# A change to a kernel

A Trainium2 kernel in Tile. Each change is traced through the code before it is run; then its result is given, and at the end why.

## The inputs

From the reference program:

~~~python
D_MODEL = 1024
BATCH = 1
SEQ = 2048
DEPTH = 1
GRID_W = 64
CTX_LEN = 256
HG_DK = 128
HG_HEADS = (D_MODEL // 2) // HG_DK
HG_DV = (D_MODEL // 2) // HG_HEADS
HG_WIDTH = HG_HEADS * HG_DV
RET_HEADS = 4
RET_DK = (D_MODEL // 2) // RET_HEADS
RET_DV = RET_DK
RET_WIDTH = RET_HEADS * RET_DV
MIX_WIDTH = HG_WIDTH + RET_WIDTH
CHUNK = 64
D_FF = ((8 * D_MODEL // 3 + 127) // 128) * 128
CONV_W = 3
ROPE_THETA = 10000.0
EPS = 1e-6
IN_SIZES = (HG_HEADS * HG_DK, HG_WIDTH, HG_HEADS * HG_DK, HG_HEADS * HG_DK, HG_WIDTH,
            RET_HEADS * RET_DK, RET_HEADS * RET_DK, RET_WIDTH, RET_WIDTH)
IN_WIDTH = sum(IN_SIZES)
IN_OFFSETS = tuple(sum(IN_SIZES[:i + 1]) for i in range(len(IN_SIZES) - 1))
kernel_name = 'hymba_hgrn2_retention_convffn_dit_block'
_drawn_inputs = setup_inputs
def setup_inputs(seed: int = 0) -> dict:
    key = jax.random.key(seed)
    ks = jax.random.split(key, 19)
    f32 = jnp.float32
    def nrm(k, shape, s):
        return jax.random.normal(k, shape, f32) * s
    x = nrm(ks[0], (BATCH, SEQ, D_MODEL), 1.0)
    c = nrm(ks[1], (BATCH, D_MODEL), 1.0)
    ctx = nrm(ks[2], (BATCH, CTX_LEN, D_MODEL), 1.0)
    c_ctx = nrm(ks[3], (D_MODEL,), 1.0)
    w_mod = nrm(ks[4], (DEPTH, D_MODEL, 6 * D_MODEL), 0.5 * D_MODEL ** -0.5)
    b_mod = nrm(ks[5], (DEPTH, 6 * D_MODEL), 0.02)
    norm1_g = 1.0 + nrm(ks[6], (DEPTH, D_MODEL), 0.02)
    w_in = nrm(ks[7], (DEPTH, D_MODEL, IN_WIDTH), D_MODEL ** -0.5)
    hgrn_lb = nrm(ks[8], (2, DEPTH + 1, HG_HEADS * HG_DK), 0.1)
    hgrn_norm_g = 1.0 + nrm(ks[9], (DEPTH, HG_WIDTH), 0.02)
    base = jnp.log(2.0 ** (5.0 + jnp.arange(RET_HEADS, dtype=f32)) - 1.0)
    ret_decay = base + nrm(ks[10], (DEPTH, 2, RET_HEADS), 0.01)
    ret_norm_g = 1.0 + nrm(ks[11], (DEPTH, RET_WIDTH), 0.02)
    w_out = nrm(ks[12], (DEPTH, MIX_WIDTH, D_MODEL), MIX_WIDTH ** -0.5)
    norm2_g = 1.0 + nrm(ks[13], (DEPTH, D_MODEL), 0.02)
    w_up = nrm(ks[14], (DEPTH, D_MODEL, 2 * D_FF), D_MODEL ** -0.5)
    conv_w = nrm(ks[15], (DEPTH, CONV_W, D_FF), CONV_W ** -0.5)
    conv_b = nrm(ks[16], (DEPTH, D_FF), 0.01)
    w_down = nrm(ks[17], (DEPTH, D_FF, D_MODEL), D_FF ** -0.5)
    final_g = 1.0 + nrm(ks[18], (D_MODEL,), 0.02)
    return {'x': x, 'c': c, 'ctx': ctx, 'c_ctx': c_ctx, 'w_mod': w_mod, 'b_mod': b_mod,
            'norm1_g': norm1_g, 'w_in': w_in, 'hgrn_lb': hgrn_lb, 'hgrn_norm_g': hgrn_norm_g,
            'ret_decay': ret_decay, 'ret_norm_g': ret_norm_g, 'w_out': w_out, 'norm2_g': norm2_g,
            'w_up': w_up, 'conv_w': conv_w, 'conv_b': conv_b, 'w_down': w_down, 'final_g': final_g}
def setup_inputs(seed=0):
    import zlib
    import numpy as np
    out = dict(_drawn_inputs(seed))
    spreads = {}
    factors = {'ctx': 3.39,
     'c_ctx': 3.307,
     'norm1_g': 5.401,
     'hgrn_lb': 3.385,
     'hgrn_norm_g': 8.0,
     'ret_norm_g': 8.0,
     'norm2_g': 8.0,
     'conv_b': 8.0,
     'final_g': 2.899}
    for name, (base, spread) in spreads.items():
        noise = np.random.default_rng([zlib.crc32(name.encode()), seed]).standard_normal(out[name].shape)
        drawn = base * np.exp(spread * noise) if base else spread * noise
        out[name] = __import__('jax').numpy.asarray(drawn.astype(out[name].dtype))
    for name, factor in factors.items():
        out[name] = (out[name] * factor).astype(out[name].dtype)
    return out
~~~

## The kernel

This version passes the check below. Parts that the changes do not touch are left out, as marked.

~~~python
from contextlib import ExitStack
from itertools import chain
import numpy as np
import concourse.bass as bass
import concourse.tile as tile
from concourse import mybir
F32 = mybir.dt.float32
F16 = mybir.dt.float16
BF16 = mybir.dt.bfloat16
I32 = mybir.dt.int32
U8 = mybir.dt.uint8
AF = mybir.ActivationFunctionType
ALU = mybir.AluOpType
PSUM = bass.MemoryType.PSUM
P = 128
SEQ = 2048
D = 1024
KT = D // P
G = 512
NG = SEQ // G
CT = 256
NH = 4
FF = 2816
NF = FF // P
NJ = NF // 2
NIN = 4608
EPS = 1e-6
WR = 2
KL = 3
B = 32
LEVELS = (1, 2, 4, 8, 16, 32, 64)
V_N1, V_N2, V_LB, V_HN, V_RN, V_BM = 0, 8, 16, 32, 36, 40
NV = 88
KEPT = ("K0", "K1", "Q0", "Q1", "FG", "KTt", "ou0")
BANKS = dict(pj=3, sc=2, tu=3)
BUFS = dict(z=14, vg=7, q=4, wr=2, xs=3, Kl=KL, A=2, gate=NG + 1)
H = G // 2
RING = 10
SEQUENCE = 0, 1, 5, 6, 4, 3, 2
def view(t, off, dims):
    return bass.AP(t.tensor, t.offset + off, [t.ap[0]] + dims)
class Kern:
    def __init__(self, ctx, tc, I, out, dbg=None):
        self.ctx, self.tc, self.nc, self.I, self.out = ctx, tc, tc.nc, I, out
        self.dbg = dbg or {}
        self.mixp = {}
        self.nkq, self.todo, self.loaded = 0, [], []
    def dump(self, name, ap):
        if name in self.dbg:
            self.nc.sync.dma_start(self.dbg[name], ap)
    def rstd(self, pool, ssq, n, count):
        nc = self.nc
        v, y, t = (self.wp.tile([P, 4], F32, tag=f"rs_{a}", bufs=1 + (a == "y"), name="rs_" + a)[:, :n] for a in "vyt")
        nc.gpsimd.tensor_scalar(v, ssq, 1.0 / count, EPS, ALU.mult, ALU.add)
        nc.gpsimd.tensor_tensor(y, v, self.mhalf[:, :n], ALU.pow)
        nc.gpsimd.tensor_tensor(t, y, y, ALU.mult)
        nc.gpsimd.tensor_tensor(t, t, v, ALU.mult)
        nc.gpsimd.tensor_scalar(t, t, -0.5, 1.5, ALU.mult, ALU.add)
        nc.gpsimd.tensor_tensor(y, y, t, ALU.mult)
        return y
    def ps(self, tag, shape, name):
        return self.psum.tile(shape, F32, tag=tag, bufs=BANKS[tag], name=name)
    def mm3(self, ps, lhs, rhs, start, stop):
        mm = self.nc.tensor.matmul
        mm(ps, lhs(0), rhs(0), start=start, stop=False, skip_group_check=True)
        mm(ps, lhs(0), rhs(1), start=False, stop=False, skip_group_check=True)
        mm(ps, lhs(1), rhs(0), start=False, stop=stop, skip_group_check=True)
    def pow2(self, pool, src, n, name):
        nc = self.nc
        t = self.wp.tile([P, n], F32, tag="p2t", bufs=2, name="p2t")
        i = pool.tile([P, n], F32, tag=name + "i", bufs=1, name="p2i")
        s = pool.tile([P, n], F32, tag=name + "s", bufs=2, name="p2s")
        ti = t.bitcast(I32)
        nc.vector.tensor_scalar(ti, src.bitcast(I32), 1, None, ALU.logical_shift_right)
        nc.vector.tensor_scalar(ti, ti, (127 << 22) + (1 << 23), None, ALU.add)
        nc.vector.tensor_scalar(ti, ti, 0x7F800000, None, ALU.bitwise_and)
        nc.vector.tensor_scalar(i, t, 2.0 ** -15, None, ALU.mult)
        nc.vector.tensor_scalar(s.bitcast(I32), i.bitcast(I32), -1, 254 << 23, ALU.mult, ALU.add)
        return s, i
    def allsum(self, cols, tag="tu"):
        o = self.ps(tag, [P, 1], "allsum")
        n = cols.shape[-1]
        for i in range(n):
            self.nc.tensor.matmul(o, self.onesq, cols[:, i:i + 1], start=i == 0, stop=i == n - 1, skip_group_check=True)
        return o
    def allmax(self, col, tag="tu"):
        row = self.ps(tag, [1, P], "row")
        self.nc.tensor.matmul(row, col, self.ident, start=True, stop=True, skip_group_check=True)
        m = self.wp.tile([1, 1], F32, tag="allmax", bufs=2, name="allmax")
        self.nc.vector.tensor_reduce(m, row, mybir.AxisListType.X, ALU.max)
        o = self.ps(tag, [P, 1], "allmax")
        self.nc.tensor.matmul(o, view(self.ones[0:1], 0, [[0, P]]), m, start=True, stop=True, skip_group_check=True)
        return o
    def setup(self):
        nc, tc, ctx, I = self.nc, self.tc, self.ctx, self.I
        self.psum = ctx.enter_context(tc.tile_pool(name="psum", bufs=1, space=PSUM))
        self.cp = cp = ctx.enter_context(tc.tile_pool(name="const", bufs=1))
        self.wp = ctx.enter_context(tc.tile_pool(name="weights", bufs=1))
        self.kp = ctx.enter_context(tc.tile_pool(name="kept", bufs=1))
        dp = ctx.enter_context(tc.tile_pool(name="dram", bufs=1, space=bass.MemoryType.DRAM))
        self.mixd = [dp.tile([P, SEQ], F32, name=f"mixd{k}") for k in range(KT)]
        self.x1d = [dp.tile([P, D], F32, name=f"x1d{i}") for i in range(SEQ // P)]
        self.actd = [[dp.tile([P, NJ, 2, G], F16, name=f"actd{m}{t}") for t in range(2)] for m in range(7)]
        self.wdd = {m: dp.tile([P, NJ, G], F32, name=f"wdd{m}") for m in (3, 4, 5, 6)}
        self.mixctx = ExitStack()
        self.mp = self.mixctx.enter_context(tc.tile_pool(name="mix", bufs=1))
        self.ep = ep = self.mixctx.enter_context(tc.tile_pool(name="early", bufs=1, side="right"))
        self.hxd = [[dp.tile([P, 4, 2, H], F16, name=f"hxd{g}{m}") for m in range(7)] for g in range(NG)]
        self.hc = [ep.tile([P, 4, 2, P], F16, name=f"hc{m}") for m in range(7)]
        self.X = {}
        self.ident = cp.tile([P, P], F32, name="ident")
        self.masks = ep.tile([P, 5 * B], U8, name="masks")
        self.mhalf = cp.tile([P, 4], F32, name="mhalf")
        nc.gpsimd.memset(self.mhalf, -0.5)
        self.ones = cp.tile([P, 1], F32, name="ones")
        nc.gpsimd.memset(self.ones, 1.0)
        self.onesq = view(self.ones, 0, [[0, P]])
        self.dqx = cp.tile([P, 2], F32, name="dqx")
        self.xx = cp.tile([P, 1], F32, name="xx")
        self.sv = cp.tile([P, NV], F32, name="sv")
        self.cw = cp.tile([P, 4 * NF], F32, name="cw")
        self.modT = cp.tile([P, 2, 48], F32, name="modT")
        self.ssqB = cp.tile([P, NH, NG], F32, name="ssqB")
        self.lb = ep.tile([P, 2, NH], F32, name="lb")
        self.omlb = ep.tile([P, 2, NH], F32, name="omlb")
        self.silc = ep.tile([P, KT], F32, name="silc")
        self.silb = self.mp.tile([P, KT, B], F32, tag="Tb", bufs=1, name="silb")
        nc.vector.memset(self.silb, 0.0)
        self.sel = ep.tile([P, 2], F32, name="sel")
        mp = self.mp
        sc = mp.tile([2 * KT, P], F32, tag="Kl", bufs=KL, name="s_c")
        q = nc.gpsimd
        nc.scalar.dma_start(sc[0:8], I["c"].rearrange("o (a p) -> (o a) p", p=P))
        nc.scalar.dma_start(sc[8:16], I["c_ctx"].rearrange("(a p) -> a p", p=P))
        nc.sync.dma_start(self.ident, I["ident"])
        self.W0, self.items0 = self.head_weights(0)
        self.mod_loads()
        s2 = mp.tile([NV, P], F32, tag="Kl", bufs=KL, name="s2")
        for v, n, src in ((V_BM, 48, I["b_mod"].rearrange("o (a p) -> (o a) p", p=P)),
                          (V_N1, 8, I["norm1_g"].rearrange("o (a p) -> (o a) p", p=P)),
                          (V_LB, 16, I["hgrn_lb"].rearrange("d l (a p) -> (d l a) p", p=P)),
                          (V_N2, 8, I["norm2_g"].rearrange("o (a p) -> (o a) p", p=P)),
                          (V_HN, 4, I["hgrn_norm_g"].rearrange("o (a p) -> (o a) p", p=P)),
                          (V_RN, 4, I["ret_norm_g"].rearrange("o (a p) -> (o a) p", p=P))):
            q.dma_start(s2[v:v + n], src)
        s1 = mp.tile([4 * NF, P], F32, tag="Kl", bufs=KL, name="s1")
        q.dma_start(s1[:3 * NF], I["conv_w"].rearrange("o j (a p) -> (o j a) p", p=P))
        q.dma_start(s1[3 * NF:], I["conv_b"].rearrange("o (a p) -> (o a) p", p=P))
        p0 = self.ps("tu", [P, P], "p0")
        nc.tensor.transpose(p0[:, :16], sc, self.ident[:16, :16])
        cc = p0[:, :16].rearrange("p (d k) -> p k d", d=2)
        si = self.silb[:, :, :2]
        nc.scalar.activation(si, cc, AF.Sigmoid)
        nc.vector.tensor_tensor(si, si, cc, ALU.mult)
        nc.vector.tensor_copy(self.silc, self.silb[:, :, 0])
        nc.vector.tensor_reduce(self.sel, view(self.ident, 0, [[1, 2], [B, P // B]]), mybir.AxisListType.X, ALU.add)
        self.smalls = s2, s1
    def small_vectors(self):
        nc = self.nc
        s2, s1 = self.smalls
        p2 = self.ps("tu", [P, P], "p2")
        nc.tensor.transpose(p2[:, :NV], s2, self.ident[:NV, :NV])
        nc.vector.tensor_copy(self.sv[:, :NV], p2[:, :NV])
        p1 = self.ps("tu", [P, P], "p1")
        nc.tensor.transpose(p1[:, :4 * NF], s1, self.ident[:4 * NF, :4 * NF])
        nc.vector.tensor_copy(self.cw, p1[:, :4 * NF])
        mf = self.mp.tile([P, 5 * B], F32, tag="Kl", bufs=KL, name="mf")
        nc.gpsimd.dma_start(mf, self.I["masks"])
        nc.vector.tensor_copy(self.masks, mf)
    def lower_bounds(self):
        nc = self.nc
        a = view(self.sv, V_LB, [[8, 2], [1, 4]])
        b = view(self.sv, V_LB + 4, [[8, 2], [1, 4]])
        tmp = self.mp.tile([P, 24], F32, tag="Tb", bufs=1, name="tmp")
        m = tmp[:, 0:8].rearrange("p (d h) -> p d h", d=2)
        e = tmp[:, 8:24].rearrange("p (s d h) -> p s d h", s=2, d=2)
        nc.vector.tensor_tensor(m, a, b, ALU.max)
# ... lines 178 to 197 left out
    def mod_loads(self):
# ... lines 199 to 201 left out
        for j4, places in ((2, ("hx",) * 4), (3, ("hx",) * 4), (0, KEPT[:4]), (1, ("FG", "KTt", "ou0", "ou1"))):
# ... lines 203 to 206 left out
            if j4 == 3:
                place = [h.rearrange("p k a t -> p (k a t)").bitcast(F32) for h in self.hc]
                place.append(self.slot_tile([P, G], F32, "qs", "x3"))
                self.x3 = self.load_rows(NG - 1, place)
# ... lines 211 to 254 left out
    def slot_tile(self, shape, dt, tag, name):
        if tag == "hx":
            return self.ep.tile(shape, dt, tag=tag, bufs=RING, name=name)
        pool = self.wp if tag in ("z", "vg", "q", "wr") else self.kp if tag in KEPT else self.fp if tag[0] in "xy" else self.mp
        return pool.tile(shape, dt, tag=tag, bufs=BUFS.get(tag, 1), name=name)
    def modulation(self, cpool, pool, gain, sc, sh, dqcol, room=1.0):
# ... lines 261 to 280 left out
        s, i = self.pow2(self.wp, self.allmax(q[:, 0:1]), 1, "w")
# ... lines 282 to 286 left out
    def load_rows(self, g, place):
        src = self.I["ctx"][0] if g is None else self.I["x"][0, g * G:(g + 1) * G]
# ... lines 289 to 293 left out
    def norm_rows(self, g, xn):
        nc = self.nc
        nt = len(xn)
        if g == NG - 1:
            self.junk = self.mp.tile([P, 512], F16, tag="qf3", bufs=1, name="junk")
        sq = self.mp.tile([P, 4, 2], F32, tag="sq8", bufs=2, name="sq8")
        for i in range(nt):
            for h in range(2):
                if g == NG - 1 or h or g in (None, 0):
# ... lines 303 to 305 left out
        ssq = self.mp.tile([P, 4], F32, tag="ssq", bufs=2, name="ssq")
        nc.vector.tensor_tensor(ssq[:, :nt], sq[:, :nt, 0], sq[:, :nt, 1], ALU.add)
        r = self.rstd(self.mp, ssq[:, :nt], nt, D)
# ... lines 309 to 320 left out
    def first_blocks(self, g, xn, places, bank, early=0):
        nc = self.nc
        n = len(xn) * P // 2
        which = int(g is None)
        X = self.hc if g is None else [None] * 7
        if g is not None:
            self.X[g] = X
        def pair(m, k, v, eng):
            if X[m] is None:
# ... lines 330 to 332 left out
            if k == 3 and g is not None:
# ... lines 334 to 418 left out
    def unit(self, mm, shape, banks, temps, evac, lin=(None, None), first=False):
        nc = self.nc
        add = nc.vector.tensor_tensor
# ... lines 422 to 454 left out
        def kept(o, ps, f):
            if lin[f] is None:
# ... lines 457 to 484 left out
    def whole(self, c, s):
        if s is None:
            return c
        self.last = self.nc.vector.tensor_tensor(s, c, s, ALU.add)
        return s
    def scaled(self, o, c, s, dq):
        if s is None:
# ... lines 492 to 502 left out
    def fm(self, W, X, n):
        def mm(ps, m, start, stop=True, w=None):
            w = W[m if w is None else w]
# ... lines 506 to 508 left out
    def tm(self, W, X, n):
        def mm(ps, m, start, stop=True, w=None):
            w = W[m if w is None else w]
# ... lines 512 to 543 left out
    def scales(self, total, dqx, tag):
        nc, kp = self.nc, self.kp
        s, i = self.pow2(self.wp, total, 1, "w")
# ... lines 547 to 549 left out
        if dqx is None:
# ... lines 551 to 554 left out
    def head_weights(self, h):
        if h < NH:
            want = [("z", "z", (1024 + h * P, 1536 + h * P)), ("q", "q", (h * P,)), ("vg", "vg", (512 + h * P, 2048 + h * P))]
        else:
            o = (h - NH) * P
            want = [("z", "z", (3072 + o, 2560 + o))]
            vg = (3584 + o, 4096 + o)
            want += [("vg", "vg", vg)] if h < 2 * NH - 1 else [("v", "vg", vg[:1]), ("g", "vg", vg[1:])]
# ... lines 563 to 565 left out
        for nm, tag, cols in want:
# ... lines 567 to 571 left out
            def start(nm=nm, tag=tag, raws=raws, st=st):
                n = len(raws)
                w = [self.slot_tile([P, 2, 4, P], F16, tag, "w_" + nm) for _ in range(7 if n == 2 else 2)]
                ssq = self.kp.tile([P, n], F32, tag=f"ssqw{n}", bufs=2, name="ssqw")
                for i, r in enumerate(raws):
                    junk = w[5 + i if n == 2 else 1].rearrange("p a k t -> p (a k t)")
                    nc.scalar.activation(junk, r.rearrange("p k t -> p (k t)"), AF.Square, scale=4.0 if n == 2 else 1.0,
                                         accum_out=ssq[:, i:i + 1])
                s, neg, dq = self.scales(self.allsum(ssq), self.dqx[:, 0:1] if h else None, "dq" + nm)
# ... lines 581 to 655 left out
    def gate_tile(self):
        return self.mp.tile([P, G], F32, tag="gate", bufs=NG + 1, name="gate")
# ... lines 658 to 751 left out
            S2 = KTt[:, 0, c] if c else pool.tile([P, P], F32, tag="S1", bufs=2, name="Sb")
            nc.vector.scalar_tensor_tensor(S2, Sb, T128[:, 1, c:c + 1], ub[:, c], ALU.mult, ALU.add)
            Sb = S2
            yield
        st["Sb"] = Sb
        opart = ou[:, 0].rearrange("p (c t) -> p c t", t=P)
        nc.scalar.copy(opart, op)
        st["grp"][g] = dict(qf=qf, Uf=Uf, T128=T128, op=opart, gate=gate)
    def slot_tiles(self, slot):
        return (self.slot_tile([P, 2, G], F32, f"ou{slot}", "ou"),
                self.mp.tile([P, G], F32, tag=f"qf{slot}", bufs=1, name="qf"))
    def fwd_state(self, pool, st, r, tag):
        nc = self.nc
        o2 = self.ps("tu", [P, 4, P], "o2")
        Sf = st["Sf"]
        for c in range(4):
            nc.tensor.matmul(o2[:, c], r["qf"][:, c * P:(c + 1) * P], Sf, start=True, stop=True, skip_group_check=True)
            S2 = r["Uf"][:, c] if c < 3 else pool.tile([P, P], F32, tag="S0", bufs=3, name="Sf")
            nc.vector.scalar_tensor_tensor(S2, Sf, r["T128"][:, 0, c:c + 1], r["Uf"][:, c], ALU.mult, ALU.add)
            Sf = S2
        st["Sf"] = Sf
        return o2
    def head_out(self, pool, o, scr):
        nc = self.nc
        ssq = pool.tile([P, 4], F32, tag="ossq", bufs=2, name="ossq")
        for c in range(4):
            nc.scalar.activation(scr, o[:, c], AF.Square, accum_out=ssq[:, c:c + 1])
        return self.rstd(pool, ssq, 4, P)
    def head_transpose(self, o):
        nc = self.nc
        tp = self.ps("tu", [P, 4, P], "otp")
        for c in range(4):
            nc.tensor.transpose(tp[:, c], o[:, c], self.ident)
        return tp
    def hg_sweep2(self, pool, h, g, st):
        nc = self.nc
        r = st["grp"][g]
        o2 = self.fwd_state(pool, st, r, "S0")
        o = r["op"]
        nc.vector.tensor_tensor(o, o, o2, ALU.add)
        nc.vector.tensor_tensor(o, o, r["gate"], ALU.mult)
        r["rs"] = self.head_out(pool, o, r["qf"][:, :P])
    def hg_sweep2b(self, pool, h, g, st):
        nc = self.nc
        r = st["grp"][g]
        nc.vector.tensor_tensor(r["op"], r["op"], view(r["rs"], 0, [[1, 4], [0, P]]), ALU.mult)
        tp = self.head_transpose(r["op"])
        m = r["qf"] if h < NH - 1 else pool.tile([P, G], F32, tag="Kl", bufs=KL, name="m")
        nc.scalar.copy(m, tp.rearrange("p c t -> p (c t)"))
        nc.scalar.dma_start(self.mixd[h][:, g * G:(g + 1) * G], m)
    def weave(self, main, filler, n_main, n_fill):
        done = 0
        for j, _ in enumerate(main):
            while filler is not None and done * n_main < (j + 1) * n_fill:
                done += 1
                if next(filler, self) is self:
                    filler = None
        for _ in filler or ():
            pass
    def step(self, h, i, W, cur, prev, pr):
        pool = self.mp
        g = NG - 1 - i
        slot = i if h % 2 == 0 else NG - 1 - i
        hg, hgp = h < NH, h - 1 < NH
        if h < 2 * NH:
            main = (self.hg_sweep1 if hg else self.ret_sweep1)(pool, h % NH, g, slot, pr, cur)
        else:
            main = iter(())
        if prev is not None:
            (self.hg_sweep2 if hgp else self.ret_sweep2)(pool, (h - 1) % NH, i, prev)
        for j in range(3):
            next(main, None)
            yield
            if i == 0 and j == (1 if hg else 0) and h < 2 * NH:
                yield from (self.hg_context if hg else self.ret_context)(pool, h % NH, W, cur)
        if h or i:
            self.tick(self.n_tick)
        if prev is not None:
            (self.hg_sweep2b if hgp else self.ret_sweep2b)(pool, (h - 1) % NH, i, prev)
        yield from main
        if h or i:
            self.tick(self.n_tick)
    def heads(self):
        nc, pool = self.nc, self.mp
        W, items = self.W0, self.items0
        self.mod_first()
        items[5][0]()
        place = [self.gate_tile() for _ in range(4)]
        xc = self.load_rows(None, place)
        self.norm_rows(NG - 1, self.x3)
        for _, comp in items[:4]:
            comp()
        self.lower_bounds()
        self.mod1 = self.modulation(self.ep, pool, view(self.sv, V_N1, [[0, 2], [1, 8]]), self.modT[:, :, 8:16],
                                    self.modT[:, :, 0:8], 0, 1.3)
        ftags = "Kl", "Kl", "qf0", "qf1", "K0", "Q0"
        for _ in self.first_blocks(NG - 1, self.x3, self.places(ftags, "ftmp"), "pj", 1):
            pass
        for _, comp in items[4:]:
            comp()
        for w, dq in W.values():
            nc.vector.tensor_tensor(dq, dq, self.dqx[:, 0:1], ALU.mult)
        prev, items = None, []
        cur = dict(grp={}, sg={})
        pr = {}
        first = self.hg_proj(pool, 0, NG - 1, W, pr, cur, True)
        zq = ("z",) * 7 + ("q",)
        rows = lambda g, tags: self.norm_rows(g, self.load_rows(g, [p() for p in self.places(tags, f"x{g}")]))
        x2 = rows(2, zq)
        for _ in self.with_blocks(first, self.first_blocks(2, x2, self.places(ftags, "ftmp"), "tu")):
            pass
        Wn = W
        for s in range(4 * 2 * NH):
            h, i = divmod(s, NG)
            hn, inn = divmod(s + 1, NG)
            if i == 0:
                if h < 2 * NH - 1:
                    Wn, items = self.head_weights(h + 1)
                    n = -(-len(items) // 6)
                    if NH <= h < 2 * NH - 1:
                        mods = [it for c in ((4, 5, 6), (7, 8, 9), (10, 11))[h - NH] for it in self.mod_later(c)]
                        pairs = [items[k:k + 2] for k in range(0, len(items), 2)]
                        none = [(None, lambda: None)] * 2
                        items = []
                        while pairs or mods:
                            items += (pairs.pop(0) if pairs else none) + (mods[:2] or none)
                            mods = mods[2:]
                        n = 4
                    self.todo += items
                else:
                    items = self.out_weights()
                    self.todo += items[:5]
                    n = 1
                self.n_tick = n
            if i == NG - 1:
                while self.todo or self.loaded:
                    self.tick(4)
                if h == 2 * NH - 1:
                    self.todo += items[5:]
            blocks = None
            if s == 0:
                for _ in self.first_blocks(None, self.norm_rows(None, xc), self.places(("A", "A", "Ta", "Kl"), "cftmp", 2), "tu"):
                    pass
                blocks = self.first_blocks(1, rows(1, ("ou1", "ou2", "ou3", "q", "qf2")), self.places(zq, "ftmp"), "pj")
            if s == 1:
                blocks = self.first_blocks(0, rows(0, ("ou2", "ou3", "qf2", "gate", "gate", "q")), self.places(zq, "ftmp"), "pj")
# ... lines 898 to 901 left out
            if hn < 2 * NH:
                filler = (self.hg_proj if hn < NH else self.ret_proj)(pool, hn % NH, NG - 1 - inn, Wn if inn == 0 else W, prn, nxt, *((True,) if blocks else ()))
                if blocks:
                    filler = self.with_blocks(filler, blocks)
            else:
                filler = chain(self.ret_gate(NH - 1, 0, W, cur), self.ret_gate(NH - 1, 1, W, cur))
            self.weave(self.step(h, i, W, cur, prev, pr), filler, (14 if h < NH else 8) + (0 if i else 19 if h < NH else 10),
                       18 if hn < NH else 14 if hn < 2 * NH - 1 else 11 if hn < 2 * NH else 8)
            pr = prn
            if i == NG - 1:
                prev, W, cur = cur, Wn, nxt
        for i in range(NG):
            self.weave(self.step(2 * NH, i, None, None, prev, None), self.ret_gate(NH - 1, i + 2, W, prev) if i < 2 else None, 3, 4)
            if i == 1:
                self.mixed_pairs(0)
    def ret_consts(self):
        nc, I = self.nc, self.I
        pool = cp = self.ep
# ... lines 920 to 936 left out
        self.Dm = cp.tile([P, NH, P], F32, name="Dm")
        self.qd = cp.tile([P, 2, NH], F32, name="qd")
        self.kd = cp.tile([P, 2, NH], F32, name="kd")
        self.cd = cp.tile([P, 2, NH], F32, name="cd")
        nc.scalar.activation(self.cd, lg.rearrange("p (d h) -> p d h", d=2), AF.Exp, scale=float(P))
# ... lines 942 to 946 left out
        for h in range(NH):
            for d in range(2):
                s = lg[:, d * NH + h:d * NH + h + 1]
# ... lines 950 to 972 left out
    def ret_context(self, pool, h, W, st):
# ... lines 974 to 978 left out
        w, dq = W["vg" if h < NH - 1 else "v"]
# ... lines 980 to 986 left out
    def ret_gate(self, h, g, W, cur):
        nc = self.nc
        w, dq = W["g"]
        X = self.features(NH + h, g, (0, 4, 2, 1))
# ... lines 991 to 994 left out
    def ret_proj(self, pool, h, g, W, pr, cur):
        nc = self.nc
        X = self.features(NH + h, g)
# ... lines 998 to 1012 left out
        if h < NH - 1:
# ... lines 1014 to 1029 left out
        with self.tc.issue_after(self.last.ins):
# ... lines 1031 to 1033 left out
    def ret_sweep1(self, pool, h, g, slot, pr, st):
# ... lines 1035 to 1066 left out
        st["grp"][g] = dict(qf=qf, Uf=Uf, T128=view(self.cd, h, [[NH, 2], [0, 4]]), op=opart)
    def ret_sweep2(self, pool, h, g, st):
# ... lines 1069 to 1074 left out
    def ret_sweep2b(self, pool, h, g, st):
# ... lines 1076 to 1092 left out
    def out_weights(self):
        nc, I = self.nc, self.I
        self.so = self.cp.tile([P, 2, KT], F32, name="so")
        self.q8 = self.cp.tile([P, KT], F32, name="q8")
# ... lines 1097 to 1099 left out
        def item(k):
            def load():
                raws[k] = self.wp.tile([P, D], F32, tag="wr", bufs=WR, name="wor")
                nc.sync.dma_start(raws[k], I["w_out"][0, k * P:(k + 1) * P])
            def comp():
# ... lines 1105 to 1113 left out
                s, i = self.pow2(self.wp, self.allsum(q), 1, "w")
                nc.vector.tensor_copy(self.so[:, 0, k:k + 1], s)
                nc.vector.tensor_copy(self.so[:, 1, k:k + 1], i)
                rk = self.wp.tile([P, 1], F32, tag="rk", bufs=2, name="rk")
                nc.vector.tensor_tensor(rk, s, gain(k), ALU.mult)
                for half in range(2):
                    v = raw[:, half * 512:half * 512 + 512]
                    nc.scalar.activation(w[half][:, 0], v, AF.Copy, scale=rk)
                    nc.vector.scalar_tensor_tensor(w[half][:, 1], v, rk, w[half][:, 0], ALU.mult, ALU.subtract)
            return load, comp
        return [item(k) for k in range(KT)]
    def mixed_pairs(self, g):
        nc, pool = self.nc, self.kp
        q = pool.tile([P, 1], F32, tag="edge", bufs=2, name="q1")
        nc.vector.tensor_reduce(q, self.ssqB[:, :, g:g + 1], mybir.AxisListType.XY, ALU.add)
        nc.vector.tensor_scalar(q, q, 1.02 * P, 1.02 * P, ALU.mult, ALU.add)
        sm, im = self.pow2(self.wp, self.allsum(q), 1, "w")
        mm = pool.tile([P, 2], F32, tag="tap", bufs=2, name="mm")
        nc.vector.tensor_reduce(mm[:, 0:1], self.so[:, 0], mybir.AxisListType.X, ALU.min)
        nc.vector.tensor_reduce(mm[:, 1:2], self.so[:, 1], mybir.AxisListType.X, ALU.max)
        nc.vector.tensor_tensor(mm[:, 0:1], mm[:, 0:1], sm, ALU.mult)
        smk = pool.tile([P, KT], F32, tag="ra", bufs=4, name="smk")
        nc.vector.tensor_scalar(smk, self.so[:, 1], mm[:, 0:1], None, ALU.mult)
        io = mm[:, 1:2]
        nc.vector.tensor_tensor(io, io, im, ALU.mult)
        o = self.nkq
        if g == 1:
            mp = [self.slot_tile([P, 1, 2, G], F16, "z" if k < 2 else "vg", "mp") for k in range(KT)]
        else:
            tags = ((f"K{1 - o}", f"Q{1 - o}", f"K{o}", f"Q{o}"), (), ("y7", "y8"), ("y9", "y10"))[g]
            mp = [self.slot_tile([P, KT // len(tags), 2, G], F16, t, "mp") for t in tags]
        n = KT // len(mp)
        dst = lambda k: mp[k // n][:, k % n]
        for k0 in range(0, KT, 2):
            f = self.wp.tile([P, 2, G], F32, tag="wr", bufs=WR, name="mxf")
            for kk in range(2):
                k = k0 + kk
                nc.sync.dma_start(f[:, kk], self.mixd[k][:, g * G:(g + 1) * G])
                nc.scalar.activation(dst(k)[:, 0], f[:, kk], AF.Copy, scale=smk[:, k:k + 1])
                nc.vector.scalar_tensor_tensor(dst(k)[:, 1], f[:, kk], smk[:, k:k + 1], dst(k)[:, 0], ALU.mult, ALU.subtract)
        self.mixp[g] = dst, io
    def x1_tiles(self, g):
        o = []
        for t in (("FG", "KTt", "ou0", "y6"), ("y11", "y12"), ("y13", "K0", "K1"), ("Q0", "Q1", "FG", "KTt"))[g]:
            n = 2 if t in ("y11", "y12", "y13") else 1
            w = self.slot_tile([P, n, D], F32, t, "x1")
            o += [w[:, i] for i in range(n)]
        return o
    def out_product(self, g):
        nc, I, wo = self.nc, self.I, self.wo
        mp, io = self.mixp[g]
        x1 = self.x1_tiles(g)
        for i in range(4):
            xi = x1[i]
            nc.sync.dma_start(xi, I["x"][0, (4 * g + i) * P:(4 * g + i + 1) * P])
            ts = slice(i * P, (i + 1) * P)
            ssq = self.kp.tile([P, 2], F32, tag="ssq", bufs=2, name="ssq2")
            for half in range(2):
                hs = slice(half * 512, half * 512 + 512)
                pp = self.ps("pj", [P, 512], "opp")
                for k in range(KT):
                    self.mm3(pp, lambda j: mp(k)[:, j, ts], lambda j: wo[k][half][:, j], k == 0, k == KT - 1)
                nc.vector.scalar_tensor_tensor(xi[:, hs], pp, io, xi[:, hs], ALU.mult, ALU.add)
                nc.scalar.activation(self.ps("tu", [P, 512], "junk"), xi[:, hs], AF.Square, accum_out=ssq[:, half:half + 1])
            nc.sync.dma_start(self.x1d[4 * g + i], xi)
            nc.gpsimd.tensor_tensor(ssq[:, 0:1], ssq[:, 0:1], ssq[:, 1:2], ALU.add)
            nc.vector.tensor_scalar(xi, xi, self.rstd(self.kp, ssq[:, 0:1], 1, D), None, ALU.mult)
        return [(x[:, :512], x[:, 512:]) for x in x1]
    def modulated(self, f, k, xn):
        A2, B2, _ = self.mod2
        self.nc.scalar.activation(f, self.transposed(xn, k, "sc"), AF.Identity, bias=B2[:, k:k + 1], scale=A2[:, k:k + 1])
    def feat_pair(self, x, v, eng):
        self.nc.scalar.copy(x[:, 0], v)
        eng.tensor_tensor(x[:, 1], v, x[:, 0], ALU.subtract)
    def second_norm_a(self, t, xa):
        place = (2, 4, 0, 3, 1, 5, 6) if t == 0 else (11, 12, 9, 8, 10, 7, 13)
        X = self.feats[t] = [None] * 7
        for m in (5, 3, 0, 1):
            X[m] = self.slot_tile([P, 4, 2, G], F16, f"y{place[m]}", "feat")
        self.held = [X[m].rearrange("p k a t -> p k (a t)").bitcast(F32) for m in (5, 3)]
        for k in range(4):
            for r in range(2):
                f = self.held[r][:, k]
                self.modulated(f, k + 4 * r, xa)
                self.feat_pair(X[r][:, k], f, self.nc.gpsimd)
        self.rest = place
    def second_norm_b(self, t, xb):
        nc = self.nc
        X = self.feats[t]
        for m in (2, 4, 6):
            X[m] = self.slot_tile([P, 4, 2, G], F16, f"y{self.rest[m]}", "feat")
        pair = self.feat_pair
        sub = lambda o, x, y: nc.vector.tensor_tensor(o, x, y, ALU.subtract)
        for k in range(4):
            if t == 0:
                f = self.slot_tile([P, 2, G], F32, ("ou0", "FG", "KTt")[k % 3], "ftmp")
                b12, b22 = f[:, 0], f[:, 1]
            else:
                b12, b22 = (self.slot_tile([P, G], F32, "q", "ftmp") for _ in range(2))
            b11, b21 = (h[:, k] for h in self.held)
            self.modulated(b12, k, xb)
            self.modulated(b22, k + 4, xb)
            yield
            sub(b11, b12, b11)
            pair(X[2][:, k], b22, nc.gpsimd)
            pair(X[4][:, k], b11, nc.vector)
            sub(b12, b22, b12)
            pair(X[6][:, k], b12, nc.gpsimd)
            sub(b22, b22, b11)
            sub(b12, b22, b21)
            pair(X[5][:, k], b22, nc.vector)
            pair(X[3][:, k], b12, nc.vector)
            yield
    def out_proj(self):
        self.mod2 = self.modulation(self.cp, self.kp, self.sv[:, V_N2:V_N2 + 8], self.modT[:, 0, 32:40],
                                    self.modT[:, 0, 24:32], 1, 4.0)
        self.feats = [None, None]
        x0 = self.out_product(0)
        self.mixed_pairs(1)
        self.mixed_pairs(2)
        self.second_norm_a(0, x0)
        x1 = self.out_product(1)
        self.mixed_pairs(3)
        for _ in self.second_norm_b(0, x1):
            pass
        x2 = self.out_product(2)
        self.ffn_setup()
        self.bg = [self.up_weights(0, 0)]
        self.work(99)
        self.second_norm_a(1, x2)
        x3 = self.out_product(3)
        self.bg = [self.second_norm_b(1, x3)]
    def work(self, n):
        while n and self.bg:
            if next(self.bg[0], self) is self:
# ... lines 1249 to 1251 left out
    def ffn_setup(self):
        nc, cp = self.nc, self.cp
        self.onesb = cp.tile([P, 1], BF16, name="onesb")
# ... lines 1255 to 1270 left out
    def up_weights(self, j, ty):
# ... lines 1272 to 1279 left out
        W = [self.slot_tile([P, 2, 4, P], F16, "z", "w7") for _ in range(7)]
        ssq = kp.tile([P, 2], F32, tag="ssqw2", bufs=2, name="ssqw")
        sqs = [W[5 + i].rearrange("p a k n -> p (a k n)").bitcast(BF16) for i in range(2)]
        for i in range(2):
            nc.scalar.activation(sqs[i], raw[i].rearrange("p k n -> p (k n)"), AF.Square, scale=4.0, accum_out=ssq[:, i:i + 1])
# ... lines 1285 to 1290 left out
        s, neg, dq = self.scales(self.allsum(ssq, "sc"), self.dqx[:, 1:2], ("dqz", "dqvg")[ty])
# ... lines 1292 to 1343 left out
    def gate_evac(self, j, t, act, ends):
        nc = self.nc
        tap = self.W[j, 0][1]
        stt = nc.vector.scalar_tensor_tensor
        def evac(f, half, c, s):
# ... lines 1349 to 1359 left out
            stt(a[:, o + 1:o + G], c[:, :G - 1], tp(0), a[:, o + 1:o + G], ALU.mult, ALU.add)
            stt(a[:, o:o + G - 1], c[:, 1:], tp(2), a[:, o:o + G - 1], ALU.mult, ALU.add)
            ends[f][n] = True
            col = lambda x, i: act[x // 2][f][:, x % 2 * G + i:x % 2 * G + i + 1]
            for x in (n - 1, n):
                if x in ends[f] and x + 1 in ends[f] and x < 3:
                    stt(col(x, G - 1), edge[:, x + 1, 0:1], tp(2), col(x, G - 1), ALU.mult, ALU.add)
                    stt(col(x + 1, 0), edge[:, x, 1:2], tp(0), col(x + 1, 0), ALU.mult, ALU.add)
# ... lines 1368 to 1389 left out
    def ahead(self, steps):
        next(steps)
        yield
    def ffn_up(self):
        U = self.up_weights(0, 1)
        self.bg.append(self.ahead(U))
        for j in range(NJ):
# ... lines 1397 to 1400 left out
            for ty in range(2):
                if j + 1 < NJ and ty:
                    self.bg.append(U)
                    U = self.up_weights(j + 1, 1)
                    self.bg.append(self.ahead(U))
                for t in range(2):
# ... lines 1407 to 1409 left out
                    if ty == 0 and t == 0:
                        self.bg += [self.ahead(U)] * (j + 1 < NJ) + [self.down_blocks(j)]
# ... lines 1412 to 1416 left out
    def down_weights(self, m, n):
# ... lines 1418 to 1420 left out
        W = [self.slot_tile([P, 4, 2, G], F16, tag, "wd") for tag in tags]
# ... lines 1422 to 1437 left out
        self.W[m] = lambda j, q: W[j // 4][:, j % 4, q]
    def act_load(self, m, t, n):
        src = self.actd[m][t]
        X = []
        for c, tag in enumerate((("y3", "y4", "y5"), ("y7", "y8", "y9"))[n % 2]):
            nj = min(4, NJ - 4 * c)
            x = self.slot_tile([P, 4, 2, G], F16, tag, "actl")
            self.nc.sync.dma_start(x[:, :nj], src[:, 4 * c:4 * c + nj])
            X.append(x)
        return lambda j, q, i: X[j // 4][:, j % 4, q, i * P:i * P + P]
    def ffn_down(self):
        nc, I, kp = self.nc, self.I, self.kp
        q = kp.tile([P, 1], F32, tag="neg", bufs=2, name="qd")
        nc.vector.tensor_tensor(self.wq[0], self.wq[0], self.wq[1], ALU.add)
        nc.vector.tensor_reduce(q, self.wq[0], mybir.AxisListType.X, ALU.max)
        nc.vector.tensor_scalar(q, q, 16.5, None, ALU.mult)
        sd, idn = self.pow2(kp, self.allmax(q, "sc"), 1, "d")
        ndn = kp.tile([P, 1], F32, tag="neg", bufs=2, name="ndn")
        nc.vector.tensor_scalar(ndn, idn, -1.0, None, ALU.mult)
        self.rj = self.ias
        nc.vector.tensor_scalar(self.rj, self.ias, sd, None, ALU.mult)
        order = (0, 5, 6, 4, 3, 2, 1)
        self.bg.append(self.down_weights(order[0], 0))
        self.work(99)
        gb = self.slot_tile([P, D], F32, "FG", "gb")
        fgb = self.slot_tile([P, D], F32, "KTt", "fgb")
        halves = ["z"] * 14 + ["q"] * 4 + ["vg"] * 7 + ["K0", "K1", "Q0", "Q1"]
        C = {}
        def place(a, t, half):
            o = []
            while len(o) < 4:
                tag = halves.pop(0)
                if tag[0] in "KQ":
                    w = self.slot_tile([P, 2, G], F32, tag, "c")
                    o += [w[:, 0], w[:, 1]]
                else:
                    o.append(self.slot_tile([P, G], F32, tag, "c"))
            for i in range(4):
                C[a, t, i, half] = o[i]
        stt = nc.vector.scalar_tensor_tensor
        ssqs = {}
        fs = self.cw[:, :32].rearrange("p (i h) -> p i h", h=2)
        def residual(a, t, i, half):
            c = C[a, t, i, half]
            row = (4 * (2 * t + (a == "B")) + i) * P
            hs = slice(half * G, half * G + G)
            x = self.slot_tile([P, G], F32, "xs", "x1l")
            nc.sync.dma_start(x, self.x1d[row // P][:, hs])
            nc.vector.tensor_tensor(c, c, gb[:, hs], ALU.mult)
            nc.vector.tensor_tensor(c, c, x, ALU.add)
            return c, x, row
        def finish(a, t, i, half, pd=None):
            if pd is None:
                c, x, row = residual(a, t, i, half)
            else:
                c, row = C[a, t, i, half], (4 * (2 * t + (a == "B")) + i) * P
                x = self.slot_tile([P, G], F32, "xs", "x1l")
                nc.vector.tensor_tensor(x, pd, gb[:, :G], ALU.mult)
                nc.vector.tensor_tensor(c, c, x, ALU.add)
            if half:
                ssqs[a, t, i] = fs[:, len(ssqs)]
            ssq = ssqs[a, t, i]
            nc.scalar.activation(x, c, AF.Square, accum_out=ssq[:, half:half + 1])
            if not half:
                nc.gpsimd.tensor_tensor(ssq[:, 0:1], ssq[:, 0:1], ssq[:, 1:2], ALU.add)
                r = self.rstd(kp, ssq[:, 0:1], 1, D)
                for half in (1, 0):
                    c, hs = C[a, t, i, half], slice(half * G, half * G + G)
                    stt(c, c, r, fgb[:, hs], ALU.mult, ALU.mult)
                    nc.sync.dma_start(self.out[0, row:row + P, hs], c)
        loads = [(n, m, t) for n, m in enumerate(order) for t in range(2)]
        nxt = self.act_load(order[0], 0, 0)
        for s, (n, m, t) in enumerate(loads):
            x = nxt
            if s + 1 < len(loads):
                nxt = self.act_load(loads[s + 1][1], loads[s + 1][2], s + 1)
            if t == 0 and n + 1 < len(order):
                self.bg.append(self.down_weights(order[n + 1], n + 1))
            if m in (0, 5):
                place("A", t, int(m == 5))
            elif m in (6, 4):
                place("B", t, int(m == 4))
            w = self.W[m]
            for i in range(4):
                pd = self.ps(("pj", "tu")[i % 2], [P, G], "pd")
                for j in range(NJ):
                    self.mm3(pd, lambda q: x(j, q, i), lambda q: w(j, q), j == 0, j == NJ - 1)
                A = lambda half: C["A", t, i, half]
                B = lambda half: C["B", t, i, half]
                if m == 0:
                    nc.scalar.activation(A(0), pd, AF.Copy, scale=idn)
                elif m == 5:
                    stt(A(1), pd, idn, A(0), ALU.mult, ALU.add)
                elif m == 1:
                    finish("A", t, i, 0, pd)
                elif m == 2:
                    stt(A(1), pd, idn, A(1), ALU.mult, ALU.add)
                    finish("A", t, i, 1)
                    residual("A", t, i, 0)
                elif m == 6:
                    stt(B(0), pd, idn, A(1), ALU.mult, ALU.add)
                elif m == 4:
                    stt(B(1), pd, idn, B(0), ALU.mult, ALU.add)
                    stt(A(1), pd, idn, A(1), ALU.mult, ALU.add)
                    finish("B", t, i, 1)
                else:
                    stt(B(0), pd, ndn, B(0), ALU.mult, ALU.add)
                    finish("B", t, i, 0)
                self.work(1)
            if m == 0 and t == 0:
                dg = self.slot_tile([P, 2, P], F32, "xs", "diag")
                self.broadcast_cols(lambda j: dg[:, j % 2], gb, 40)
                fg = I["final_g"]
                nc.sync.dma_start(fgb, bass.AP(fg.tensor, fg.offset, [[0, P], [1, D]]))
            if t == 1:
                self.work(99)
                if m == 2:
                    nc.vector.tensor_scalar(gb[:, :G], gb[:, :G], idn, None, ALU.mult)
    def run(self):
        nc, tc, ctx = self.nc, self.tc, self.ctx
        self.setup()
        self.heads()
        self.mixctx.close()
        self.fp = ctx.enter_context(tc.tile_pool(name="feats", bufs=1, side="right"))
        self.out_proj()
        self.ffn_up()
        self.ffn_down()
def _consts():
# ... lines 1566 to 1604 left out
~~~

## The check

Each version is built for the chip and then run in the instruction-level simulator with its race detector on. The run must end, and the outputs must be finite and agree with the reference within bounds. A version can fail by a data race, a semaphore race, a deadlock, NaN or inf, wrong values, a read of memory that it has not written, or a refusal by the build. The simulator fills memory that was never written with NaN and refuses most reads of bytes that still belong to an earlier tile. Tile gives a tile its slot at its first write; tiles of one tag take their slots in the order in which the code first writes them, while other ready work may be reordered; a deadlock over slots is found when the kernel is built. The race detector takes semaphore waits and drains, with what follows from them, as order. Queue order serves between TensorE's matmuls and transposes, except in the row-tile case below; on another engine it does not order a compute instruction's write after an earlier compute instruction's read, whatever the distance. It also counts as data races, when nothing orders them, two engines on one PSUM bank and 32-partition quadrant, reads included; two matmuls from different row tiles of one tiling mode into one bank and quadrant; and two Pool instructions in which different Q7 cores both read or both write the same 16 partitions, the cores being counted from each operand's start partition. A wait on an engine's compute instruction covers its earlier compute instructions. Most reads of SBUF or PSUM bytes last written under another tensor's name are refused, padding included.

## Change 1, to the kernel above

~~~diff
--- before.py
+++ after.py
@@ -50,13 +50,13 @@
             self.nc.sync.dma_start(self.dbg[name], ap)
     def rstd(self, pool, ssq, n, count):
         nc = self.nc
-        v, y, t = (self.wp.tile([P, 4], F32, tag=f"rs_{a}", bufs=1 + (a == "y"), name="rs_" + a)[:, :n] for a in "vyt")
-        nc.gpsimd.tensor_scalar(v, ssq, 1.0 / count, EPS, ALU.mult, ALU.add)
-        nc.gpsimd.tensor_tensor(y, v, self.mhalf[:, :n], ALU.pow)
-        nc.gpsimd.tensor_tensor(t, y, y, ALU.mult)
-        nc.gpsimd.tensor_tensor(t, t, v, ALU.mult)
-        nc.gpsimd.tensor_scalar(t, t, -0.5, 1.5, ALU.mult, ALU.add)
-        nc.gpsimd.tensor_tensor(y, y, t, ALU.mult)
+        y, t = (self.wp.tile([P, 4], F32, tag=f"rs_{a}", bufs=1 + (a == "y"), name="rs_" + a)[:, :n] for a in "yt")
+        add, root = EPS * count, float(count) ** 0.5
+        stt = nc.gpsimd.scalar_tensor_tensor
+        nc.gpsimd.tensor_scalar(y, ssq, add, -0.5, ALU.add, ALU.pow)
+        stt(t, ssq, add, y, ALU.add, ALU.mult)
+        stt(t, t, -0.5 * root, y, ALU.mult, ALU.mult)
+        stt(y, t, 1.5 * root, y, ALU.add, ALU.mult)
         return y
     def ps(self, tag, shape, name):
         return self.psum.tile(shape, F32, tag=tag, bufs=BANKS[tag], name=name)
@@ -110,8 +110,6 @@
         self.X = {}
         self.ident = cp.tile([P, P], F32, name="ident")
         self.masks = ep.tile([P, 5 * B], U8, name="masks")
-        self.mhalf = cp.tile([P, 4], F32, name="mhalf")
-        nc.gpsimd.memset(self.mhalf, -0.5)
         self.ones = cp.tile([P, 1], F32, name="ones")
         nc.gpsimd.memset(self.ones, 1.0)
         self.onesq = view(self.ones, 0, [[0, P]])
@@ -1176,7 +1174,7 @@
                 nc.vector.scalar_tensor_tensor(xi[:, hs], pp, io, xi[:, hs], ALU.mult, ALU.add)
                 nc.scalar.activation(self.ps("tu", [P, 512], "junk"), xi[:, hs], AF.Square, accum_out=ssq[:, half:half + 1])
             nc.sync.dma_start(self.x1d[4 * g + i], xi)
-            nc.gpsimd.tensor_tensor(ssq[:, 0:1], ssq[:, 0:1], ssq[:, 1:2], ALU.add)
+            nc.vector.tensor_tensor(ssq[:, 0:1], ssq[:, 0:1], ssq[:, 1:2], ALU.add)
             nc.vector.tensor_scalar(xi, xi, self.rstd(self.kp, ssq[:, 0:1], 1, D), None, ALU.mult)
         return [(x[:, :512], x[:, 512:]) for x in x1]
     def modulated(self, f, k, xn):
@@ -1499,7 +1497,7 @@
             ssq = ssqs[a, t, i]
             nc.scalar.activation(x, c, AF.Square, accum_out=ssq[:, half:half + 1])
             if not half:
-                nc.gpsimd.tensor_tensor(ssq[:, 0:1], ssq[:, 0:1], ssq[:, 1:2], ALU.add)
+                nc.vector.tensor_tensor(ssq[:, 0:1], ssq[:, 0:1], ssq[:, 1:2], ALU.add)
                 r = self.rstd(kp, ssq[:, 0:1], 1, D)
                 for half in (1, 0):
                     c, hs = C[a, t, i, half], slice(half * G, half * G + G)
~~~

### Trace

1. The hunks, in order.
 - `rstd`: tag `rs_v` (1 slot) goes. `rs_y` (2 slots) and `rs_t` (1 slot) stay, each [P, 4] F32 cut to `[:, :n]`. Six Pool instructions become one `tensor_scalar` and three `scalar_tensor_tensor`. `ssq` is now read by two instructions.
 - `setup`: `self.mhalf` and its Pool memset go.
 - `out_product`: the sum of the two `ssq` columns moves from Pool to VectorE.
 - `finish` in `ffn_down`: the same move, on a slice of `self.cw`.

2. Algebra of `rstd`. Write S for `ssq`, N for `count`, A = S + N·EPS.
 - `tensor_scalar(y, ssq, add, -0.5, ALU.add, ALU.pow)` gives y = A^-0.5.
 - `stt(t, ssq, add, y, ALU.add, ALU.mult)` gives t = A·y. The printed call `stt(A(1), pd, idn, A(0), ALU.mult, ALU.add)` fixes the argument order as (in0 op0 scalar) op1 in1.
 - `stt(t, t, -0.5 * root, y, ALU.mult, ALU.mult)` gives t = -0.5·√N·A·y².
 - `stt(y, t, 1.5 * root, y, ALU.add, ALU.mult)` gives √N·y·(1.5 - 0.5·A·y²).
 The target is (S/N + EPS)^-0.5 = √N·A^-0.5. One Newton step on A^-0.5, times √N, is exactly that.

3. Numbers. For N = 1024, `add` is 1.024e-3 and `root` is 32. For S = 1024, y is about 0.03125, t becomes about 1, then -16, and the last line gives (−16 + 48)·0.03125 = 1.0. For N = 128 (`head_out`), `add` is 1.28e-4 and `root` is about 11.314; S = 128 gives y = 0.0884, t = -5.657, then (16.971 − 5.657)·0.0884 = 1.0. For S = 0 the base is still positive, so `pow` has no zero or negative base. Rounding stays near fp32 because the Newton step is kept.

4. Is the old scaling left in a caller? The callers printed are `self.rstd(self.mp, ssq[:, :nt], nt, D)`, `self.rstd(pool, ssq, 4, P)`, and the two with `1, D`. All pass raw sums of squares and use the returned reciprocal root, so step 2 gives each the same quantity as before.

5. Aliasing inside the chain. The third instruction writes `t` over its own `t` at the same addresses and step, and the fourth writes `y` over `y` while reading `t`. Each output element depends on the same element of its inputs, so no element is overwritten before another needs it. At most four elements per partition are involved.

6. Pool dependences. The Trainium skill's GPSIMD page says successive Pool instructions are not a barrier between Q7 cores. All operands here start at partition 0 and span 128 partitions, so core k reads and writes partitions 16k to 16k+15 in every one of the four. No core meets another's partitions. The read-after-write and write-after-read pairs on `y` and `t` are tile accesses, for which Tile emits the waits.

7. Who writes the bytes first? `y` is written in full over `[:, :n]` by the first line, before any read. `t` is written in full by the second before the third reads it. `ssq` is written by ACT accumulators or a VectorE sum before the call, and the second read of it falls in the same call with no write between. Columns beyond n are not touched: with n = 1 the caller's scalar is `y[:, :1]`, and with n = 4 `view(r["rs"], 0, [[1, 4], [0, P]])` reads the four columns written.

8. Slots. Could the removal of `rs_v` change a lifetime into a cycle? `rs_y` is first written once per call, in call order, as before, and its two slots are released by the same final readers. In `hg_sweep2` the `rs` stays live until `hg_sweep2b`; that interval is unchanged. `rs_t` is both written and last read inside one call, so one slot suffices. `ssq` is held one instruction further, by a reader which needs only `y` (already written) and the `t` slot (freed by the previous call's last line). That closes without a cycle.

9. `mhalf` removal. Its one printed reader was the deleted `tensor_tensor(y, v, self.mhalf[:, :n], ALU.pow)`. Sections marked as left out cannot be checked for another reader. Nothing else takes its place in `cp`, so space only shrinks.

10. Legality of the new operands. The tiles are F32 in SBUF, and the scalars are Python floats (`float(count) ** 0.5`), hence immediates. `ssq` is SBUF in every printed call: `ossq`, `ssq2`, a `cw` slice, and the `ssq` tile of `norm_rows`. No Pool operand is PSUM, which the GPSIMD page forbids. `pow` already runs on Pool in the passing code, as a tensor op; here it is the second op of a two-op `tensor_scalar`, a form used there with mult and add. Is `scalar_tensor_tensor` accepted on Pool? Every printed use in the old code is on `nc.vector`, and the Trainium skill does not say that Pool accepts or refuses it. This question stays open and is the main risk.

11. `out_product` move. ACT writes `ssq[:, half:half + 1]` for both halves; VectorE then sums the columns into column 0; Pool reads column 0 twice; VectorE scales `xi` by `y`. ACT to VectorE to Pool to VectorE are all tile dependences. The added VectorE instruction waits on the two ACT squares, which wait only on earlier VectorE writes to `xi[:, hs]`, so no loop forms. Its two SBUF inputs both start at partition 0, so the quadrant hang does not apply.

12. `finish` move. For `half` = 1 the slice `fs[:, len(ssqs)]` is assigned: keys (a, t, i) number 2·2·4 = 16, and `fs` holds 16 pairs in 32 of the 88 `cw` columns. ACT writes column 1 on the earlier call and column 0 on the `half` = 0 call. The sum then runs on VectorE and `rstd` follows; the final `stt(c, c, r, fgb[:, hs], ...)` waits for `y`. For `m == 1`, column 1 came at `m == 2`, earlier in `order`; for B, `m == 4` precedes `m == 3`. Both columns are written before the sum.

13. Weighing. The arithmetic, lifetimes, first writes and cross-engine order close. The riskiest new access is the second read of `ssq` by Pool, closed by `stt(t, ssq, add, y, ALU.add, ALU.mult)` running before any new write of that tile. What remains is a possible refusal of `scalar_tensor_tensor` or of two-op `pow` on Pool, which no printed line establishes. The forecast is a pass, with a build refusal as the chief alternative.

Verdict before the run: it passes the check (chance of passing: 74 in 100).

### Result

The version was refused by the build.

~~~text
AssertionError: tensor_scalar on nc.gpsimd: op0=add and op1=pow must each be one of bypass, add, subtract, mult, max, min, is_equal, is_gt, is_ge, is_le, is_lt, the Pool engine's TENSOR_SCALAR op set (neuron-cc: NCC_IXCG966 "Instruction engine check failed (Pool)"; a bit-vector op pair is a Vector-engine-only form there, NCC_IBIR766). not_equal and the bit-vector ops run on nc.vector.tensor_scalar; divide, pow, mod and abs_max on neither engine's tensor_scalar
  line 1557, in run: self.heads()
  line 839, in heads: self.norm_rows(NG - 1, self.x3)
  line 306, in norm_rows: r = self.rstd(self.mp, ssq[:, :nt], nt, D)
  line 56, in rstd: nc.gpsimd.tensor_scalar(y, ssq, add, -0.5, ALU.add, ALU.pow)
~~~

## Trying a fix

The message refuses `op1=pow` in Pool's `tensor_scalar`; `op0=add` is in the listed set. Step 13 left that refusal open. The line is `nc.gpsimd.tensor_scalar(y, ssq, add, -0.5, ALU.add, ALU.pow)`, line 56, first reached from `norm_rows`. The change set it off by folding the old `tensor_tensor` pow, which the passing version builds on Pool, into a scalar form. Moving the line to VectorE would not help, since the message denies `pow` to both engines' `tensor_scalar`. A repair that keeps `pow` has to supply the exponent as a tensor: `self.mhalf` and its memset return, and `y` takes S + N·EPS by mult and add, then the power in place. `rs_v` stays gone, as do the separate multiplications. No other printed `tensor_scalar` uses `pow`.

~~~diff
--- before.py
+++ after.py
@@ -54,5 +54,6 @@
         add, root = EPS * count, float(count) ** 0.5
         stt = nc.gpsimd.scalar_tensor_tensor
-        nc.gpsimd.tensor_scalar(y, ssq, add, -0.5, ALU.add, ALU.pow)
+        nc.gpsimd.tensor_scalar(y, ssq, 1.0, add, ALU.mult, ALU.add)
+        nc.gpsimd.tensor_tensor(y, y, self.mhalf[:, :n], ALU.pow)
         stt(t, ssq, add, y, ALU.add, ALU.mult)
         stt(t, t, -0.5 * root, y, ALU.mult, ALU.mult)
@@ -111,4 +112,6 @@
         self.ident = cp.tile([P, P], F32, name="ident")
         self.masks = ep.tile([P, 5 * B], U8, name="masks")
+        self.mhalf = cp.tile([P, 4], F32, name="mhalf")
+        nc.gpsimd.memset(self.mhalf, -0.5)
         self.ones = cp.tile([P, 1], F32, name="ones")
         nc.gpsimd.memset(self.ones, 1.0)
~~~

Both replaced lines use operator forms that the passing kernel already builds on Pool, and `mhalf` is written in `setup` before any call. The in-place power is elementwise on equal partitions, and `const` only regains its old 16 bytes per partition. The build stopped before reaching the three Pool `scalar_tensor_tensor` lines, so their acceptance is still unproved. That is the chief risk; the arithmetic and the slots are expected to hold. Chance of passing: 62 in 100.

The patched version was refused by the build.

~~~text
ValueError: I-342: Engine Pool is invalid for TensorScalarPtr instruction. Must be DVE. A scalar_tensor_tensor runs only on the Vector engine (DVE), and the compiler refuses the program. Use nc.vector.scalar_tensor_tensor
  line 1560, in run: self.heads()
  line 842, in heads: self.norm_rows(NG - 1, self.x3)
  line 309, in norm_rows: r = self.rstd(self.mp, ssq[:, :nt], nt, D)
  line 58, in rstd: stt(t, ssq, add, y, ALU.add, ALU.mult)
~~~

### A second try, on top of the first

The run shows the first fault gone: the build passes lines 56 and 57, the `tensor_scalar` and the restored power, and stops at line 58 on a fault they hid. Message I-342 says that `scalar_tensor_tensor` runs only on the Vector engine and not on Pool. The change set this off with `stt = nc.gpsimd.scalar_tensor_tensor`, used by three lines for the fused Newton step; step 10 had left its acceptance open. A repair has to put these three on VectorE. Respelling them as Pool `tensor_scalar` and `tensor_tensor` calls would give back the six or more Pool instructions that the change removed. Binding `stt` to `nc.vector` mends all three at once and keeps the change's arithmetic. Every other printed use is already on `nc.vector`.

~~~diff
--- before.py
+++ after.py
@@ -53,5 +53,5 @@
         y, t = (self.wp.tile([P, 4], F32, tag=f"rs_{a}", bufs=1 + (a == "y"), name="rs_" + a)[:, :n] for a in "yt")
         add, root = EPS * count, float(count) ** 0.5
-        stt = nc.gpsimd.scalar_tensor_tensor
+        stt = nc.vector.scalar_tensor_tensor
         nc.gpsimd.tensor_scalar(y, ssq, 1.0, add, ALU.mult, ALU.add)
         nc.gpsimd.tensor_tensor(y, y, self.mhalf[:, :n], ALU.pow)
~~~

The three lines become an instruction form the kernel already builds on VectorE. Tile orders Pool's power before the first, and each in-place write is elementwise. All inputs start at partition 0. The new risk is that `rs_t` and the last use of `ssq` now depend on VectorE's queue, so a slot cycle could appear through a left-out line. Slot counts and write order stay the same, which makes that unlikely; rounding is still refined by one Newton step. Chance of passing: 85 in 100.

The patched version passed the check.

Both refusals are gone, and the patched version passes the check; it was not run on a chip. The patch cures the fault. It gives up the fused power and the chain on Pool alone: `rstd` now takes two Pool and three VectorE instructions. The second cause says "the six or more Pool instructions that the change removed"; the change turned six into four. It also says that a repair "has to put these three on VectorE"; the Newton step could instead be spelled out in Pool `tensor_tensor` and `tensor_scalar` calls, as the old code did, at the cost of more instructions. The "16 bytes" of `mhalf` are its data, and its slot is padded.

## Why change 1 failed

The rule comes from the first message: an op is legal per instruction form, and `pow` is on neither engine's `tensor_scalar`. The old code kept the two apart, with scaling and offset in an allowed mult and add pair and the power in a `tensor_tensor`, its exponent read from a tile filled by `nc.gpsimd.memset(self.mhalf, -0.5)`.

The second rule comes from the second message: a `scalar_tensor_tensor` runs only on VectorE. The old Newton step used only `tensor_tensor` and `tensor_scalar` on Pool, which the build accepts.

On a chip. The build refuses this version, so no program exists and nothing reaches a chip.

The trace in hindsight. Step 10 had both faults in view. It noted that `pow` "already runs on Pool in the passing code, as a tensor op; here it is the second op of a two-op `tensor_scalar`", a form seen there only with mult and add, and let it go. It took legality in one instruction as near enough to legality in another. It called `scalar_tensor_tensor` on Pool "the main risk", and the first try's run showed that to be a real second fault, hidden behind the first. Step 13 named both as possible refusals but still forecast a pass.

The old code held a clue to each. It kept a whole constant tile, `self.mhalf`, just to give `pow` an exponent, while a `tensor_scalar` stood one line above with scalar slots of its own. And every printed `scalar_tensor_tensor` was on `nc.vector`, while the Pool chain spelled out its multiplications one by one.

The algebra of step 2 recounts correctly. Step 3 has one wrong number: for N = 1024 the first `t` is A·y = 1024 · 0.03125 = 32, not about 1; the later values, -16 and 1.0, are right. Step 11 says the ACT squares wait only on earlier VectorE writes to `xi[:, hs]`; they also write `self.ps("tu", [P, 512], "junk")` and the `ssq` tile, so they can wait for those slots too, as they did before the change.

To carry over. When a change moves ALU ops into a different instruction form or to a different engine, check that the engine takes that instruction at all, and then each op against its op set there; `pow` passing in `tensor_tensor` on Pool said nothing for `tensor_scalar`.
